# A change to a kernel

A Trainium2 kernel in Tile. Each change is traced through the code before it is run; then its result is given, and at the end why.

## The inputs

From the reference program:

~~~python
D_MODEL = 1024
BATCH = 1
SEQ = 512
DEPTH = 2
HEAD_DIM = 64
EPS = 1e-6
DA_HEADS = 4
DA_QK = HEAD_DIM
DA_V = 2 * HEAD_DIM
DA_WIDTH = DA_HEADS * DA_V
Q_BLOCK = 128
ROPE_THETA = 500000.0
ROT_DIM = HEAD_DIM // 4
SC_WIDTH = 256
SC_GROUPS = 4
CONV_W = 3
GLA_HEADS = 4
GLA_DK = 32
GLA_DV = 64
GLA_KW = GLA_HEADS * GLA_DK
GLA_VW = GLA_HEADS * GLA_DV
GLA_GATE_RANK = 16
GLA_GATE_TEMP = 16.0
GLA_CHUNK = 64
MIX_WIDTH = DA_WIDTH + SC_WIDTH + GLA_VW
IN_SIZES = (DA_HEADS * 2 * DA_QK, DA_HEADS * 2 * DA_QK, DA_WIDTH,
            SC_WIDTH, SC_WIDTH, SC_WIDTH,
            GLA_KW, GLA_KW, GLA_VW, GLA_VW, GLA_GATE_RANK)
IN_WIDTH = 3088
PEER_HEADS = 8
PEER_NKEYS = 128
PEER_EXPERTS = PEER_NKEYS * PEER_NKEYS
PEER_HALF = 128
PEER_QDIM = 2 * PEER_HALF
PEER_TOPK = 16
PEER_TOKEN_BLOCK = 128
kernel_name = "hymba_style_diffattn_shortconv_gla_peer"
_drawn_inputs = setup_inputs
def setup_inputs(seed: int = 0) -> dict:
    key = jax.random.key(seed)
    ks = jax.random.split(key, 24)
    f32 = jnp.float32
    L, D = DEPTH, D_MODEL
    nrm = lambda k, shape, s: jax.random.normal(k, shape, f32) * s
    return {
        "x": jax.random.normal(ks[0], (BATCH, SEQ, D), f32),
        "positions": jnp.broadcast_to(jnp.arange(SEQ, dtype=jnp.int32), (BATCH, SEQ)),
        "norm_mix": 1.0 + nrm(ks[1], (L, D), 0.02),
        "w_in": nrm(ks[2], (L, D, IN_WIDTH), D ** -0.5),
        "lam_q1": nrm(ks[3], (L, DA_QK), 0.1),
        "lam_k1": nrm(ks[4], (L, DA_QK), 0.1),
        "lam_q2": nrm(ks[5], (L, DA_QK), 0.1),
        "lam_k2": nrm(ks[6], (L, DA_QK), 0.1),
        "diff_norm": 1.0 + nrm(ks[7], (L, DA_V), 0.02),
        "conv_w": nrm(ks[8], (L, CONV_W, SC_WIDTH), CONV_W ** -0.5),
        "gla_w_gate2": nrm(ks[9], (L, GLA_GATE_RANK, GLA_KW), GLA_GATE_RANK ** -0.5),
        "gla_b_gate": nrm(ks[10], (L, GLA_KW), 0.1),
        "gla_norm": 1.0 + nrm(ks[11], (L, GLA_DV), 0.02),
        "w_out": nrm(ks[12], (L, MIX_WIDTH, D), MIX_WIDTH ** -0.5),
        "norm_ffn": 1.0 + nrm(ks[13], (L, D), 0.02),
        "peer_w_q": nrm(ks[14], (L, D, PEER_HEADS * PEER_QDIM), D ** -0.5),
        "peer_keys1": nrm(ks[15], (L, PEER_NKEYS, PEER_HALF), PEER_HALF ** -0.5),
        "peer_keys2": nrm(ks[16], (L, PEER_NKEYS, PEER_HALF), PEER_HALF ** -0.5),
        "peer_u": nrm(ks[17], (L, PEER_EXPERTS, D), D ** -0.5),
        "peer_v": nrm(ks[18], (L, PEER_EXPERTS, D), (PEER_HEADS * PEER_TOPK) ** -0.5),
        "norm_final": 1.0 + nrm(ks[19], (D,), 0.02),
    }
def setup_inputs(seed=0):
    import zlib
    import numpy as np
    out = dict(_drawn_inputs(seed))
    spreads = {}
    factors = {'diff_norm': 3.967,
     'gla_b_gate': 3.33,
     'gla_norm': 6.576,
     'norm_ffn': 7.18,
     'norm_final': 2.841}
    for name, (base, spread) in spreads.items():
        noise = np.random.default_rng([zlib.crc32(name.encode()), seed]).standard_normal(out[name].shape)
        drawn = base * np.exp(spread * noise) if base else spread * noise
        out[name] = __import__('jax').numpy.asarray(drawn.astype(out[name].dtype))
    for name, factor in factors.items():
        out[name] = (out[name] * factor).astype(out[name].dtype)
    return out
~~~

## The kernel

This version passes the check below. Parts that the changes do not touch are left out, as marked.

~~~python
import math
from contextlib import ExitStack
import concourse.bass as bass
import concourse.tile as tile
from concourse import mybir
F32 = mybir.dt.float32
F32R = mybir.dt.float32r
BF16 = mybir.dt.bfloat16
F16 = mybir.dt.float16
I32 = mybir.dt.int32
U32 = mybir.dt.uint32
AF = mybir.ActivationFunctionType
OP = mybir.AluOpType
AX = mybir.AxisListType
PSUM = bass.MemoryType.PSUM
DRAM = bass.MemoryType.DRAM
P = 128
T = 512
TB = T // P
D = 1024
KD = D // P
DEPTH = 2
EPS = 1e-6
NH = 8
NK = 16
# ... lines 26 to 37 stand in the diff
            1.0313385246263351e-05]
TWO_PI = [6.28125, 0.0019378662109375, -2.562999725341797e-06, 3.968374073792802e-09]
# ... lines 40 to 47 left out
class K:
    def __init__(self, ctx, tc, ins, out, taps=None):
        self.ctx, self.tc, self.nc = ctx, tc, tc.nc
        self.ins, self.out, self.taps = ins, out, taps or {}
    def tap(self, name, ap):
        if name in self.taps:
            self.nc.sync.dma_start(self.taps[name], ap)
    def mm3(self, ps, ah, al, bh, bl, first=True, last=True):
        mm = self.nc.tensor.matmul
        mm(ps, ah, bh, start=first, stop=False)
        mm(ps, ah, bl, start=False, stop=False)
        mm(ps, al, bh, start=False, stop=last)
    def split(self, hi, lo, src):
        self.nc.scalar.copy(hi, src)
        self.last = self.nc.vector.tensor_tensor(lo, src, hi.bitcast(F32), op=OP.subtract)
    def setup(self):
        nc, tc, ctx = self.nc, self.tc, self.ctx
        cp = self.cp = ctx.enter_context(tc.tile_pool(name="const", bufs=1))
        self.act = ctx.enter_context(tc.tile_pool(name="act", bufs=1))
        self.sm = ctx.enter_context(tc.tile_pool(name="small", bufs=4))
        self.psA = ctx.enter_context(tc.tile_pool(name="psA", bufs=4, space=PSUM))
        self.psB = ctx.enter_context(tc.tile_pool(name="psB", bufs=2, space=PSUM))
        self.psC = ctx.enter_context(tc.tile_pool(name="psC", bufs=2, space=PSUM))
        self.dr = ctx.enter_context(tc.tile_pool(name="dram", bufs=1, space=DRAM))
        self.x = cp.tile([P, TB, D], F32, name="x")
        nc.sync.dma_start(self.x, self.ins["x"].rearrange("(b p) d -> p b d", p=P))
        self.ident = cp.tile([P, P], F32, name="ident")
        nc.sync.dma_start(self.ident, self.ins["c_ident"])
        self.identb = cp.tile([P, P], BF16, name="identb")
        nc.scalar.copy(self.identb, self.ident)
        self.one = cp.tile([P, 1], F32, name="one")
        nc.vector.memset(self.one, 1.0)
        self.causal = cp.tile([P, P], BF16, name="causal")
        nc.gpsimd.memset(self.causal, 0.0)
        nc.gpsimd.affine_select(out=self.causal, in_=self.causal, compare_op=OP.is_ge, fill=-1.0e30,
                                base=0, pattern=[[-1, P]], channel_multiplier=1)
        self.starts = cp.tile([P, 16], F16, name="starts")
# ... lines 85 to 94 left out
    def rope_tables(self):
        nc, cp = self.nc, self.cp
        with self.tc.tile_pool(name="ropet", bufs=1) as rp:
# ... lines 98 to 122 left out
    def rsqrt(self, ss, n):
# ... lines 124 to 132 left out
        for _ in range(3):
            nc.vector.tensor_tensor(t, y, y, op=OP.mult)
            nc.vector.scalar_tensor_tensor(t, t, -0.5, v, op0=OP.mult, op1=OP.mult)
            nc.vector.scalar_tensor_tensor(y, t, 1.5, y, op0=OP.add, op1=OP.mult)
        return y
    def x_rstd(self, tb, pool):
        ss = self.sm.tile([P, 1], F32, tag="ss", name="ss")
        sq = pool.tile([P, D], F32, tag="sq", name="sq", bufs=1)
        self.nc.scalar.activation(sq, self.x[:, tb], AF.Square, accum_out=ss)
# ... lines 142 to 148 stand in the diff
                rstd = self.x_rstd(tb, np_)
                xn = keep if keep is not None and tb == TB - 1 else np_.tile([P, D], F32, tag="xn", name="xn", bufs=2)
                nc.vector.scalar_tensor_tensor(xn, self.x[:, tb], rstd, grow, op0=OP.mult, op1=OP.mult)
                for kk in range(0, KD, 4):
                    ps = self.psB.tile([P, 4, P], F32, tag="b", name="psn")
                    for i in range(4):
                        nc.tensor.transpose(ps[:, i], xn[:, (kk + i) * P:(kk + i + 1) * P], self.ident)
                    s = slice(tb * P, tb * P + P)
                    nc.scalar.copy(hi[:, kk:kk + 4, s], ps)
                    nc.vector.tensor_tensor(lo[:, kk:kk + 4, s], ps, hi[:, kk:kk + 4, s].bitcast(F32), op=OP.subtract)
    def new_act(self):
        hi = self.act.tile([P, KD, T], F32R, tag="ahi", name="ahi")
        lo = self.act.tile([P, KD, T], F32R, tag="alo", name="alo")
        return hi, lo
    def mixer(self, L):
# ... lines 164 to 170 stand in the diff
            qT = mp.tile([P, 4, T], F32, name="qT")
            kT = mp.tile([P, 4, T], F32, name="kT")
            va = mp.tile([P, TB, T], F32, name="va")
            z = mp.tile([P, 2, T + 2], F32, name="z")
            mgh = mp.tile([P, 2, T], F32R, name="mgh")
            mgl = mp.tile([P, 2, T], F32R, name="mgl")
            mch = mp.tile([P, 2, T], F32R, name="mch")
            mcl = mp.tile([P, 2, T], F32R, name="mcl")
# ... lines 179 to 188 stand in the diff
                sg = gp.tile([P, TB, 256], F32, name="sg")
                lr = gp.tile([16, T], F32, tag="ks", name="lr", bufs=2)
                def slab(c0, n):
                    w = max(n, P)
                    wh = wp.tile([P, KD, w], F32R, tag="wh", name="wh")
                    wl = wp.tile([P, KD, w], F32R, tag="wl", name="wl")
                    for kh in range(0, KD, 2):
                        raw = wp.tile([P, 2, w], F32, tag="wraw", name="wraw", bufs=3)
                        if n < w:
                            nc.vector.memset(raw, 0.0)
                        nc.sync.dma_start(raw[:, :, 0:n],
                                          ins["w_in"][L].rearrange("(k p) c -> p k c", p=P)[:, kh:kh + 2, c0:c0 + n])
                        self.split(wh[:, kh:kh + 2], wl[:, kh:kh + 2], raw)
                    return wh, wl
# ... lines 203 to 209 stand in the diff
                        yield j, ps
# ... lines 211 to 223 stand in the diff
                    if j == 0:
# ... lines 225 to 232 stand in the diff
                gdone = 0.0
                def fill(upto):
                    nonlocal gdone
                    while gdone < upto:
                        gdone += next(side, 1e9)
                fill(10)
# ... lines 239 to 259 stand in the diff
                                                       op0=OP.mult, op1=OP.add)
                    ys.append(y)
# ... lines 262 to 284 stand in the diff
                for k in range(0, KD, 2):
                    raw = op_.tile([P, 2, D], F32, tag="woraw", name="woraw", bufs=2)
# ... lines 287 to 295 stand in the diff
                    a, b = (mch, mcl) if k < 6 else (mgh, mgl)
# ... lines 297 to 303 stand in the diff
                                     k == korder[0], k == korder[-1])
# ... lines 305 to 314 stand in the diff
        nc.scalar.copy(t, ps.rearrange("p b (g d) -> p b g d", d=64))
        m = pool.tile([P, 4, 2, 4, 8], F32, tag="rm", name="rm")
        c = bc(self.cos[:, tbs], [[8, 2], [0, 4], [1, 8]])
        s = bc(self.sin[:, tbs], [[8, 2], [0, 4], [1, 8]])
        r1, r2 = t[:, :, :, 0:8], t[:, :, :, 8:16]
        nc.vector.tensor_tensor(m[:, 0], r1, c, op=OP.mult)
        nc.vector.tensor_tensor(m[:, 1], r2, s, op=OP.mult)
        nc.vector.tensor_tensor(m[:, 2], r1, s, op=OP.mult)
# ... lines 323 to 334 stand in the diff
        for m in range(2):
            r = slice(64 * m, 64 * m + 64)
            nc.scalar.copy(qz[r, :, m], qT[r, :, s])
        po = self.psB.tile([P, 4, P], F32, tag="b", name="po")
        for h in range(4):
            st = self.sm.tile([P, 8], F32, tag="st", name="st")
            pss = []
            for m in range(2):
                ps = self.psA.tile([P, T], F32, tag="a", name="pss")
                nc.tensor.matmul(ps[:, 0:nk], qz[:, h, m], kT[:, h, 0:nk], start=True, stop=False)
                nc.tensor.matmul(ps[:, tb * P:nk], self.identb, self.causal, start=False, stop=True)
                nc.vector.tensor_reduce(st[:, m:m + 1], ps[:, 0:nk], axis=AX.X, op=OP.max)
                pss.append(ps)
            nc.vector.tensor_scalar(st[:, 2:4], st[:, 0:2], -0.125, None, op0=OP.mult)
            e = ap.tile([P, 2, T], F32, tag="e", name="e")
            for m in range(2):
                nc.scalar.activation(e[:, m, 0:nk], pss[m][:, 0:nk], AF.Exp, bias=st[:, 2 + m:3 + m],
                                     scale=0.125, accum_out=st[:, 4 + m:5 + m])
            nc.vector.reciprocal(st[:, 6:8], st[:, 4:6])
            nc.vector.tensor_tensor(st[:, 7:8], st[:, 7:8], lam, op=OP.mult)
# ... lines 355 to 361 stand in the diff
            nc.scalar.copy(aT[:, 0:tb + 1], tr[:, 0:tb + 1])
# ... lines 363 to 372 stand in the diff
        nc.vector.tensor_reduce(ss, o, axis=AX.X, op=OP.add)
        rstd = self.rsqrt(ss, hd)
# ... lines 375 to 383 stand in the diff
        nc.vector.scalar_tensor_tensor(dl, tr, gain, dh.bitcast(F32), op0=OP.mult, op1=OP.subtract)
    def gla(self, L, gq, gk, gv, sg, lr, mgh, mgl, gp):
        nc, tc, ins = self.nc, self.tc, self.ins
        NC, C = 8, 64
        wg2 = gp.tile([16, P], F32, name="wg2")
        nc.sync.dma_start(wg2, ins["gla_w_gate2"][L])
        bgate = gp.tile([P, 1], F32, name="bgate")
        nc.sync.dma_start(bgate, ins["gla_b_gate"][L].rearrange("(p o) -> p o", o=1))
        ggain = gp.tile([P, 1], F32, name="ggain")
# ... lines 393 to 404 left out
        reset = gp.tile([P, T], F32, tag="ld", name="reset", bufs=2)
        nc.gpsimd.memset(reset, 1.0)
        nc.gpsimd.memset(reset.rearrange("p (n c) -> p n c", c=C)[:, :, 0:1], 0.0)
        def tmp(name):
            return gp.tile([P, T], F32, tag="tmp", name=name, bufs=2)
# ... lines 410 to 413 left out
        nc.scalar.activation(az, az, AF.Exp, scale=-1.0)
# ... lines 415 to 423 left out
        at = gp.tile([P, TB, 4, P], F32, name="at")
        nc.gpsimd.memset(at, 0.0)
        def level(li, s):
            if s:
                n = T // (2 * s)
                d = gp.tile([P, T], F32, tag="ld", name="ld", bufs=2)
# ... lines 430 to 432 left out
                nc.vector.tensor_tensor(dv[:, :, 0], r, bv[:, :, 0], op=OP.subtract)
                nc.vector.tensor_tensor(dv[:, :, 1], bv[:, :, 1], r, op=OP.subtract)
                nc.scalar.activation(d, d, AF.Exp)
                ks = gp.tile([P, T], F32, tag="ks", name="ks", bufs=2)
                qs = gp.tile([P, TB, 4, P], F32, tag="qs", name="qs", bufs=1)
                nc.vector.tensor_tensor(ks, gk, d, op=OP.mult)
                nc.vector.tensor_tensor(qs, qbm, bc(d, [[P, TB], [0, 4], [1, P]]), op=OP.mult)
# ... lines 440 to 446 stand in the diff
        levels = [(li, s) for li, s in enumerate((32, 16, 8, 4, 2, 1, 0))]
        level(*levels[0])
        yield 5
        dec = gp.tile([P, NC], F32, name="dec")
        nc.scalar.activation(dec, b3[:, :, C - 1:C].rearrange("p n o -> p (n o)"), AF.Exp)
        kd = tmp("kd")
        nc.vector.tensor_tensor(kd.rearrange("p (n c) -> p n c", c=C), bc(b[:, C - 1:T], [[C, NC], [0, C]]), b3,
# ... lines 454 to 460 stand in the diff
        nc.scalar.copy(kdT, trk)
        yield 3
        level(*levels[1])
        yield 6
        S = gp.tile([P, NC - 1, 256], F32, name="S")
# ... lines 466 to 488 left out
        for tb in range(TB):
            pg = self.psB.tile([P, 256], F32, tag="b", name="pg")
            t0 = tb * P
            if tb:
                nc.tensor.matmul(pg, qe[:, 0, t0:t0 + P], S[:, 2 * tb - 1], start=True, stop=False)
            nc.tensor.matmul(pg, qe[:, 1, t0:t0 + P], S[:, 2 * tb], start=(tb == 0), stop=False)
# ... lines 495 to 519 stand in the diff
            xg = pp.tile([P, D], F32, name="xg")
# ... lines 521 to 542 stand in the diff
            GL = pp.tile([P, TD], F16, name="GL")
            gat = pp.tile([P, P], F32, name="gat")
            idx = pp.tile([P, P], I32, name="idx")
# ... lines 546 to 552 stand in the diff
                                             in_offset=bass.IndirectOffsetOnAxis(ap=idx[:, k:k + 1], axis=0))
                return r
            def gathered():
                for k in range(P):
                    r = rows("u_rows", k)
                    sc = gp.tile([P, D], F32, tag="gscr", name="gscr", bufs=1)
                    nc.vector.scalar_tensor_tensor(sc, r, 1.0, xg, op0=OP.mult, op1=OP.mult, accum_out=hd[:, k:k + 1])
# ... lines 560 to 569 left out
            side = gathered()
            done = 0
            want = 0.0
            def tick(n):
                nonlocal done, want
                want += n
# ... lines 576 to 582 stand in the diff
                            yield from self.route(V12[3], I12[3], rp, gat, idx=idx, base=L * NCH * P)
                            yield None
                        if tb == TB - 1:
                            continue
                        gt = rp.tile([P, P], F32, tag="gt", name="gt")
                        yield from self.route(V12[tb], I12[tb], rp, gt, hk=(E1, E2, GH, GL), tb=tb)
                        for bt in range(P // TBAT):
# ... lines 590 to 598 stand in the diff
                        w = next(work, 1e9)
                        if w is None:
                            live = True
                        else:
# ... lines 603 to 661 stand in the diff
        nc.vector.max_index(i[:, 0:8], v[:, 0:8], s)
        nc.vector.match_replace(s, v[:, 0:8], s, NEG)
        nc.vector.max(v[:, 8:16], s)
        nc.vector.max_index(i[:, 8:16], v[:, 8:16], s)
    def route(self, V12, I12, rp, gate, hk=None, tb=0, idx=None, base=0):
        nc = self.nc
        cand = rp.tile([P, NH, NCAND], F32, tag="cand", name="cand")
# ... lines 669 to 683 left out
        gt = gate.rearrange("p (h k) -> p h k", h=NH)
# ... lines 685 to 687 left out
        nc.vector.tensor_reduce(zs, gt, axis=AX.X, op=OP.add)
        nc.vector.reciprocal(zs, zs)
        nc.vector.tensor_tensor(gt, gt, bc(zs, [[1, NH], [0, NK]]), op=OP.mult)
# ... lines 691 to 725 left out
        tr = self.psC.tile([P, 3, P], F32, tag="c", name="rtr2")
# ... lines 727 to 734 left out
    def gate_matrix(self, bt, E1, E2, GH, GL, G, hp):
        nc = self.nc
        stg = hp.tile([P, NCH, TBAT], F32, tag="stg", name="stg")
        for o in range(TBAT // OHT):
            t0 = bt * TBAT + o * OHT
# ... lines 740 to 751 left out
            for g in range(ng):
                ps = self.psA.tile([P, 4, P], F32, tag="a", name="psg")
# ... lines 754 to 757 left out
                nc.scalar.activation(stg[:, :, q:q + 4].rearrange("p e t -> p t e"), ps, AF.Copy, scale=1.0 / GSCALE)
# ... lines 759 to 765 stand in the diff
                rstd = self.x_rstd(tb, fp)
                y = fp.tile([P, D], F32, tag="fy", name="fy")
                nc.vector.scalar_tensor_tensor(y, self.x[:, tb], rstd, g, op0=OP.mult, op1=OP.mult)
                nc.sync.dma_start(self.out[tb * P:tb * P + P, :], y)
def trunk(tc, ins, out, taps=None, stages=None):
    with ExitStack() as ctx:
        k = K(ctx, tc, ins, out, taps)
        k.setup()
        for L in range(DEPTH):
            k.mixer(L)
            k.tap(f"xm{L}", k.x)
            if stages == "mixer":
                return
            k.peer(L)
            k.tap(f"xp{L}", k.x)
            if stages == "one":
                return
        k.final()
def lay_out(inputs):
    import numpy as np
    a = {n: np.asarray(v) for n, v in inputs.items()}
    L = DEPTH
    r = {}
    r["x"] = a["x"].reshape(T, D)
# ... lines 790 to 806 left out
def kernel(**inputs):
# ... lines 808 to 812 left out
    ins = {n[3:]: nc.dram_tensor(n, v.shape, mybir.dt.from_np(v.dtype), kind="ExternalInput").ap()
# ... lines 814 to 819 left out
~~~

## The check

Each version is built for the chip and then run in the instruction-level simulator with its race detector on. The run must end, and the outputs must be finite and agree with the reference within bounds. A version can fail by a data race, a semaphore race, a deadlock, NaN or inf, wrong values, a read of memory that it has not written, or a refusal by the build. The simulator fills memory that was never written with NaN and refuses most reads of bytes that still belong to an earlier tile. Tile gives a tile its slot at its first write; tiles of one tag take their slots in the order in which the code first writes them, while other ready work may be reordered; a deadlock over slots is found when the kernel is built.

## Change 1, to the kernel above

~~~diff
--- before.py
+++ after.py
@@ -26,12 +26,20 @@
 NCH = 128
 IN_W = 3088
 TD = 384
-NPRE = 72
+NPRE = 76
 NROW = 4
-RATE = (0.8, 3.0, 0.8)
+NVR = 3
+NHT = 4
+NW = 3
+NUR = 3
+NUW = 3
+LAG = 2
+GE = 8
+NG = 2
+RATE = (0.8, 2.8, 1.0)
 DVE_STEP = 2.6
-ROUTE_AT = 1
-TBAT = 32
+ROUTE_AT = 0
+TBAT = 16
 OHT = 16
 INV_FREQ = [1.0, 0.1939227432012558, 0.03760603070259094, 0.007292664609849453,
             0.0014142135623842478, 0.00027424818836152554, 5.3182957344688475e-05,
@@ -142,7 +150,7 @@
         return self.rsqrt(ss, D)
     def norm_T(self, gain, hi, lo, keep=None):
         nc = self.nc
-        with self.tc.tile_pool(name="normt", bufs=1) as np_:
+        with self.tc.tile_pool(name="normt", bufs=1, reuse_waits="tile") as np_:
             grow = np_.tile([P, D], F32, name="grow")
             nc.sync.dma_start(grow, gain.partition_broadcast(P))
             for tb in range(TB):
@@ -164,7 +172,7 @@
         nc, tc, ins = self.nc, self.tc, self.ins
         lam_init = 0.8 - 0.6 * math.exp(-0.3 * L)
         with ExitStack() as mc:
-            mp = mc.enter_context(tc.tile_pool(name="mix", bufs=1))
+            mp = mc.enter_context(tc.tile_pool(name="mix", bufs=1, reuse_waits="tile"))
             lamv = mp.tile([P, 4, 64], F32, name="lamv")
             dgain = mp.tile([P, 1], F32, name="dgain")
             cw = mp.tile([P, 2, 3], F32, name="cw")
@@ -179,10 +187,25 @@
             nc.vector.memset(z[:, :, 0:2], 0.0)
             hh, hl = self.new_act()
             self.norm_T(ins["norm_mix"][L:L + 1, :], hh, hl)
+            for i, n in enumerate(("lam_q1", "lam_k1", "lam_q2", "lam_k2")):
+                nc.sync.dma_start(lamv[:, i], ins[n][L:L + 1, :].partition_broadcast(P))
+            nc.sync.dma_start(dgain, ins["diff_norm"][L].rearrange("(p o) -> p o", o=1))
+            lt = mp.tile([P, 64], F32, name="lt")
+            ld = mp.tile([P, 2], F32, name="ld")
+            for i in range(2):
+                nc.vector.scalar_tensor_tensor(lt, lamv[:, 2 * i], 1.0, lamv[:, 2 * i + 1], op0=OP.mult,
+                                               op1=OP.mult, accum_out=ld[:, i:i + 1])
+            le = mp.tile([P, 2], F32, name="le")
+            nc.scalar.activation(le, ld, AF.Exp)
+            lam = mp.tile([P, 1], F32, name="lam")
+            nc.vector.tensor_tensor(lam, le[:, 0:1], le[:, 1:2], op=OP.subtract)
+            nc.vector.tensor_scalar(lam, lam, lam_init, None, op0=OP.add)
+            nc.vector.tensor_scalar(dgain, dgain, 1.0 - lam_init, None, op0=OP.mult)
             with ExitStack() as wc:
-                wp = wc.enter_context(tc.tile_pool(name="wpool", bufs=2))
-                qp = wc.enter_context(tc.tile_pool(name="qkn", bufs=2))
-                gp = wc.enter_context(tc.tile_pool(name="gla", bufs=1))
+                wp = wc.enter_context(tc.tile_pool(name="wpool", bufs=2, reuse_waits="tile"))
+                qp = wc.enter_context(tc.tile_pool(name="qkn", bufs=2, reuse_waits="tile"))
+                gc = wc.enter_context(ExitStack())
+                gp = gc.enter_context(tc.tile_pool(name="gla", bufs=1, side="right", reuse_waits="tile"))
                 gq = gp.tile([P, T], F32, name="gq")
                 gk = gp.tile([P, T], F32, name="gk")
                 gv = gp.tile([P, TB, 256], F32, name="gv")
@@ -203,7 +226,7 @@
                 def across(c0, n=256):
                     wh, wl = slab(c0, n)
                     for j in range(max(n, P) // P):
-                        ps = self.psA.tile([P, T], F32, tag="a", name="psp")
+                        ps = self.psC.tile([P, T], F32, tag="c", name="psp")
                         for k in range(KD):
                             self.mm3(ps, wh[:, k, j * P:j * P + P], wl[:, k, j * P:j * P + P], hh[:, k], hl[:, k],
                                      k == 0, k == KD - 1)
@@ -211,13 +234,15 @@
                 def down(c0):
                     wh, wl = slab(c0, 256)
                     for pr in range(TB // 2):
-                        ps = self.psA.tile([P, 2, 256], F32, tag="a", name="psp")
+                        ps = self.psC.tile([P, 2, 256], F32, tag="c", name="psp")
                         for i in range(2):
                             t0 = (2 * pr + i) * P
                             for k in range(KD):
                                 self.mm3(ps[:, i], hh[:, k, t0:t0 + P], hl[:, k, t0:t0 + P], wh[:, k], wl[:, k],
                                          k == 0, k == KD - 1)
                         yield slice(2 * pr, 2 * pr + 2), ps
+                for tbs, ps in down(2560):
+                    nc.scalar.copy(gv[:, tbs], ps)
                 for j, ps in across(3072, 16):
                     nc.scalar.copy(lr, ps[0:16])
                 for j, ps in across(2304):
@@ -225,8 +250,6 @@
                         nc.scalar.activation(gq, ps, AF.Copy, scale=32.0 ** -0.5)
                     else:
                         nc.scalar.copy(gk, ps)
-                for tbs, ps in down(2560):
-                    nc.scalar.copy(gv[:, tbs], ps)
                 for tbs, ps in down(2816):
                     nc.scalar.activation(sg[:, tbs], ps, AF.Silu)
                 side = self.gla(L, gq, gk, gv, sg, lr, mgh, mgl, gp)
@@ -239,21 +262,30 @@
                 for i in range(4):
                     for tbs, ps in down(256 * i):
                         self.rope_T(ps, (qT, kT)[i // 2], i % 2, tbs, qp)
-                    fill(10 + 8 * (i + 1))
+                    fill(10 + 10.5 * (i + 1))
                 for i in range(2):
                     for tbs, ps in down(1024 + 256 * i):
                         nc.scalar.copy(va[:, tbs, 256 * i:256 * i + 256], ps)
-                    fill(42 + 8 * (i + 1))
+                    fill(52 + 10.5 * (i + 1))
+                fill(1e9)
+                gc.close()
+                ap = mc.enter_context(tc.tile_pool(name="attn", bufs=2, side="right", reuse_waits="tile"))
+                qz = [ap.tile([P, 4, 2, P], F32, name=f"qz{i}", bufs=1) for i in range(2)]
+                for t in qz:
+                    nc.gpsimd.memset(t, 0.0)
+                heads = []
+                def attend(tb):
+                    heads.append(self.diff_attention(tb, qT, kT, va, qz[tb % 2], lam, ap))
+                attend(0)
                 for j, ps in across(2048):
                     nc.scalar.copy(z[:, j, 2:], ps)
-                fill(66)
+                attend(1)
                 for j, ps in across(1792):
                     nc.vector.tensor_tensor(z[:, j, 2:], ps, z[:, j, 2:], op=OP.mult)
-                fill(1e9)
                 nc.sync.dma_start(cw, ins["conv_w"][L])
                 ys = []
                 for j in range(2):
-                    y = gp.tile([P, T], F32, tag="ld", name="y", bufs=2)
+                    y = qp.tile([P, T], F32, tag="qkn", name="y", bufs=2)
                     nc.vector.tensor_scalar(y, z[:, j, 0:T], cw[:, j, 0:1], None, op0=OP.mult)
                     for w in (1, 2):
                         nc.vector.scalar_tensor_tensor(y, z[:, j, w:w + T], cw[:, j, w:w + 1], y,
@@ -262,23 +294,8 @@
                 for j, ps in across(1536):
                     nc.vector.tensor_tensor(ys[j], ys[j], ps, op=OP.mult)
                     self.split(mch[:, j], mcl[:, j], ys[j])
-            self.tap("qT", qT)
-            for i, n in enumerate(("lam_q1", "lam_k1", "lam_q2", "lam_k2")):
-                nc.sync.dma_start(lamv[:, i], ins[n][L:L + 1, :].partition_broadcast(P))
-            nc.sync.dma_start(dgain, ins["diff_norm"][L].rearrange("(p o) -> p o", o=1))
-            lt = mp.tile([P, 64], F32, name="lt")
-            ld = mp.tile([P, 2], F32, name="ld")
-            for i in range(2):
-                nc.vector.scalar_tensor_tensor(lt, lamv[:, 2 * i], 1.0, lamv[:, 2 * i + 1], op0=OP.mult,
-                                               op1=OP.mult, accum_out=ld[:, i:i + 1])
-            le = mp.tile([P, 2], F32, name="le")
-            nc.scalar.activation(le, ld, AF.Exp)
-            lam = mp.tile([P, 1], F32, name="lam")
-            nc.vector.tensor_tensor(lam, le[:, 0:1], le[:, 1:2], op=OP.subtract)
-            nc.vector.tensor_scalar(lam, lam, lam_init, None, op0=OP.add)
-            nc.vector.tensor_scalar(dgain, dgain, 1.0 - lam_init, None, op0=OP.mult)
             mh, ml = self.new_act()
-            with tc.tile_pool(name="wout", bufs=1) as op_, tc.tile_pool(name="attn", bufs=2) as ap:
+            with tc.tile_pool(name="wout", bufs=1, reuse_waits="tile") as op_:
                 wh = op_.tile([P, KD, D], F32R, name="woh")
                 wl = op_.tile([P, KD, D], F32R, name="wol")
                 korder = (6, 7, 4, 5, 0, 1, 2, 3)
@@ -287,9 +304,6 @@
                     nc.sync.dma_start(raw, ins["w_out"][L].rearrange("(k p) c -> p k c", p=P)[:, korder[k]:korder[k] + 2])
                     for i in range(2):
                         self.split(wh[:, korder[k] + i], wl[:, korder[k] + i], raw[:, i])
-                qz = [ap.tile([P, 4, 2, P], F32, name=f"qz{i}", bufs=1) for i in range(2)]
-                for t in qz:
-                    nc.gpsimd.memset(t, 0.0)
                 def chunk(k, s):
                     if k < 4:
                         return mh[:, k, s], ml[:, k, s]
@@ -297,7 +311,7 @@
                     return a[:, k % 2, s], b[:, k % 2, s]
                 def out_proj(tb):
                     for nh in range(2):
-                        ps = self.psA.tile([P, T], F32, tag="a", name="pso")
+                        ps = self.psC.tile([P, T], F32, tag="c", name="pso")
                         n = slice(nh * 512, nh * 512 + 512)
                         for k in korder:
                             self.mm3(ps, *chunk(k, slice(tb * P, tb * P + P)), wh[:, k, n], wl[:, k, n],
@@ -305,10 +319,12 @@
                         xs = self.x[:, tb, n]
                         nc.vector.tensor_tensor(xs, xs, ps, op=OP.add)
                 for tb in range(TB):
-                    self.diff_attention(tb, qT, kT, va, qz[tb % 2], lam, dgain, mh, ml, ap)
-                    if tb:
-                        out_proj(tb - 1)
-                out_proj(TB - 1)
+                    if tb > 1:
+                        attend(tb)
+                    t = slice(tb * P, tb * P + P)
+                    self.head_out(heads[tb], dgain, mh[:, 0:4, t], ml[:, 0:4, t])
+                for tb in range(TB):
+                    out_proj(tb)
     def rope_T(self, ps, dst, half, tbs, pool):
         nc = self.nc
         t = pool.tile([P, 2, 4, 64], F32, tag="qkn", name="qkn")
@@ -323,12 +339,12 @@
         nc.vector.tensor_tensor(m[:, 3], r2, c, op=OP.mult)
         nc.vector.tensor_tensor(r1, m[:, 0], m[:, 1], op=OP.subtract)
         nc.vector.tensor_tensor(r2, m[:, 2], m[:, 3], op=OP.add)
-        tr = self.psB.tile([P, 2, 2, P], F32, tag="b", name="rtr")
+        tr = self.psA.tile([P, 2, 2, P], F32, tag="a", name="rtr")
         for h in range(2):
             for b in range(2):
                 nc.tensor.transpose(tr[:, h, b], t[:, b, 2 * h:2 * h + 2, :], self.ident)
         nc.scalar.copy(dst[:, 2 * half:2 * half + 2, tbs.start * P:tbs.stop * P], tr.rearrange("p h b t -> p h (b t)"))
-    def diff_attention(self, tb, qT, kT, va, qz, lam, dgain, mh, ml, ap):
+    def diff_attention(self, tb, qT, kT, va, qz, lam, ap):
         nc = self.nc
         nk = (tb + 1) * P
         s = slice(tb * P, tb * P + P)
@@ -355,7 +371,7 @@
             nc.vector.tensor_scalar(e[:, 1, 0:nk], e[:, 1, 0:nk], st[:, 7:8], None, op0=OP.mult)
             nc.vector.scalar_tensor_tensor(e[:, 0, 0:nk], e[:, 0, 0:nk], st[:, 6:7], e[:, 1, 0:nk],
                                            op0=OP.mult, op1=OP.subtract)
-            tr = self.psC.tile([P, 4, P], F32, tag="c", name="atr")
+            tr = self.psB.tile([P, 4, P], F32, tag="b", name="atr")
             for kb in range(tb + 1):
                 nc.tensor.transpose(tr[:, kb], e[:, 0, kb * P:kb * P + P], self.ident)
             aT = ap.tile([P, 4, P], F32, tag="aT", name="aT")
@@ -363,10 +379,9 @@
             for kb in range(tb + 1):
                 nc.tensor.matmul(po[:, h], aT[:, kb], va[:, kb, h * P:h * P + P],
                                  start=(kb == 0), stop=(kb == tb))
-        self.head_norm(po, 4, P, ap, dgain, mh[:, 0:4, s], ml[:, 0:4, s])
-    def head_norm(self, po, nh, hd, pool, gain, dh, dl, gate=None):
+        return self.head_norm(po, 4, P, ap)
+    def head_norm(self, po, nh, hd, pool, gate=None):
         nc = self.nc
-        n = nh * hd
         o = pool.tile([P, nh, hd], F32, tag="ho", name="ho", bufs=2)
         ss = self.sm.tile([P, nh], F32, tag="hss", name="hss")
         nc.scalar.activation(o, po, AF.Square)
@@ -375,9 +390,11 @@
         nc.vector.tensor_tensor(o, po, bc(rstd, [[1, nh], [0, hd]]), op=OP.mult)
         if gate is not None:
             nc.vector.tensor_tensor(o, o, gate, op=OP.mult)
-        nt = n // P
-        tr = self.psC.tile([P, nt, P], F32, tag="c", name="htr")
-        of = o.rearrange("p h d -> p (h d)")
+        return o.rearrange("p h d -> p (h d)")
+    def head_out(self, of, gain, dh, dl):
+        nc = self.nc
+        nt = of.shape[1] // P
+        tr = self.psB.tile([P, nt, P], F32, tag="b", name="htr")
         for i in range(nt):
             nc.tensor.transpose(tr[:, i], of[:, i * P:i * P + P], self.ident)
         nc.scalar.activation(dh, tr, AF.Copy, scale=gain)
@@ -440,7 +457,7 @@
             else:
                 ks, qs = gk, qbm
             for tb in range(TB):
-                pst = self.psC.tile([P, 4, P], F32, tag="c", name="pst")
+                pst = self.psA.tile([P, 4, P], F32, tag="a", name="pst")
                 nc.tensor.matmul(pst, ks[:, tb * P:tb * P + P], qs[:, tb].rearrange("p h i -> p (h i)"),
                                  start=True, stop=True)
                 nc.vector.copy_predicated(at[:, tb], bc(lmask[:, li], [[0, 4], [1, P]]), pst)
@@ -454,7 +471,7 @@
                                 op=OP.subtract)
         nc.scalar.activation(kd, kd, AF.Exp)
         nc.vector.tensor_tensor(kd, kd, gk, op=OP.mult)
-        trk = self.psC.tile([P, TB, P], F32, tag="c", name="trk")
+        trk = self.psA.tile([P, TB, P], F32, tag="a", name="trk")
         for tb in range(TB):
             nc.tensor.transpose(trk[:, tb], kd[:, tb * P:tb * P + P], self.ident)
         kdT = gp.tile([P, TB, P], F32, name="kdT")
@@ -495,25 +512,18 @@
             for h in range(4):
                 nc.tensor.matmul(pg[:, 64 * h:64 * h + 64], at[:, tb, h], gv[:, tb, 64 * h:64 * h + 64],
                                  start=False, stop=(h == 3))
-            self.head_norm(pg.rearrange("p (h e) -> p h e", e=64), 4, 64, gp, ggain, mgh[:, :, t0:t0 + P],
-                           mgl[:, :, t0:t0 + P], gate=sg[:, tb].rearrange("p (h e) -> p h e", e=64))
+            of = self.head_norm(pg.rearrange("p (h e) -> p h e", e=64), 4, 64, gp,
+                                gate=sg[:, tb].rearrange("p (h e) -> p h e", e=64))
+            self.head_out(of, ggain, mgh[:, :, t0:t0 + P], mgl[:, :, t0:t0 + P])
             yield 4
-    def load_split(self, src):
-        nc = self.nc
-        raw = self.up.tile([P, KD, P], F32, tag="uraw", name="uraw", bufs=3)
-        nc.sync.dma_start(raw, src)
-        h = self.up.tile([P, KD, P], F32R, tag="uh", name="uh", bufs=2)
-        l = self.up.tile([P, KD, P], F32R, tag="ul", name="ul", bufs=2)
-        self.split(h, l, raw)
-        return h, l
     def peer(self, L):
         nc, tc, ins = self.nc, self.tc, self.ins
         G = self.dr.tile([TD // TBAT, P, NCH, TBAT], F32, tag="G", name="G")
         H = self.dr.tile([NPRE, P, TD], F32, tag="H", name="H")
         xh, xl = self.new_act()
         with ExitStack() as pc:
-            self.up = pc.enter_context(tc.tile_pool(name="ustream", bufs=2))
-            pp = pc.enter_context(tc.tile_pool(name="peer", bufs=1))
+            self.up = pc.enter_context(tc.tile_pool(name="ustream", bufs=2, reuse_waits="tile"))
+            pp = pc.enter_context(tc.tile_pool(name="peer", bufs=1, reuse_waits="tile"))
             keys = pp.tile([P, 2, P], F32, name="keys")
             nc.sync.dma_start(keys[:, 0], ins["peer_keys1"][L])
             nc.sync.dma_start(keys[:, 1], ins["peer_keys2"][L])
@@ -521,22 +531,69 @@
             self.norm_T(ins["norm_ffn"][L:L + 1, :], xh, xl, xg)
             V12 = [pp.tile([P, 2, NH, NK], F32, name=f"V12_{tb}") for tb in range(TB)]
             I12 = [pp.tile([P, 2, NH, NK], U32, name=f"I12_{tb}") for tb in range(TB)]
-            with tc.tile_pool(name="qtop", bufs=2) as qp:
-                for h in range(NH):
-                    for w in range(2):
-                        wh, wl = self.load_split(ins["peer_w_q"][L, 2 * h + w])
-                        ps = self.psA.tile([P, T], F32, tag="a", name="psq")
-                        for k in range(KD):
-                            self.mm3(ps, wh[:, k], wl[:, k], xh[:, k], xl[:, k], k == 0, k == KD - 1)
-                        qt = qp.tile([P, T], F32, tag="qt", name="qt")
-                        nc.scalar.copy(qt, ps)
-                        pss = self.psC.tile([P, TB, P], F32, tag="c", name="pss2")
-                        for tb in range(TB):
-                            nc.tensor.matmul(pss[:, tb], qt[:, tb * P:tb * P + P], keys[:, w], start=True, stop=True)
-                        sc = qp.tile([P, TB, P], F32, tag="sc", name="sc")
-                        nc.scalar.copy(sc, pss)
-                        for tb in range(TB):
-                            self.top16(sc[:, tb], V12[tb][:, w, h], I12[tb][:, w, h])
+            pin = tc.keep_in_program_order
+            gt, us, uw, vs, vw, hs, ws = {}, {}, {}, {}, {}, {}, {}
+            NQ = 2 * NH
+            def load_u(c):
+                if c < NCH:
+                    us[c] = self.up.tile([P, KD, P], F32, tag="uraw", name="uraw", bufs=NUR)
+                    pin(nc.sync.dma_start(us[c], ins["peer_u"][L, c] if c >= 0 else ins["peer_w_q"][L, c + NQ]))
+            def split(hi, lo, src, pin=pin):
+                pin(nc.scalar.copy(hi, src))
+                self.last = pin(nc.vector.tensor_tensor(lo, src, hi.bitcast(F32), op=OP.subtract))
+                return hi, lo
+            def split_u(c, pin=pin):
+                if c < NCH:
+                    uw[c] = split(self.up.tile([P, KD, P], F32R, tag="uh", name="uh", bufs=NUW),
+                                  self.up.tile([P, KD, P], F32R, tag="ul", name="ul", bufs=NUW), us.pop(c), pin)
+            def hidden(c, pin=pin):
+                uh, ul = uw.pop(c)
+                ps = self.psB.tile([P, TD], F32, tag="b", name="psh")
+                for k in range(KD):
+                    self.mm3(ps, uh[:, k], ul[:, k], xh[:, k, 0:TD], xl[:, k, 0:TD], k == 0, k == KD - 1)
+                hs[c] = self.up.tile([P, TD], F32, tag="ht", name="ht", bufs=NHT)
+                pin(nc.scalar.activation(hs[c], ps, AF.Gelu))
+            free = lambda i: i
+            qp = pc.enter_context(tc.tile_pool(name="qtop", bufs=2, reuse_waits="tile"))
+            scores = {}
+            def query(j, ps):
+                w = j % 2
+                qt = qp.tile([P, T], F32, tag="qt", name="qt", bufs=1)
+                nc.scalar.copy(qt, ps)
+                pss = self.psC.tile([P, TB, P], F32, tag="c", name="pss2")
+                for tb in range(TB):
+                    nc.tensor.matmul(pss[:, tb], qt[:, tb * P:tb * P + P], keys[:, w], start=True, stop=True)
+                scores[j] = qp.tile([P, TB, P], F32, tag="sc", name="sc")
+                nc.scalar.copy(scores[j], pss)
+            def best(j):
+                sc = scores.pop(j)
+                for tb in range(TB):
+                    self.top16(sc[:, tb], V12[tb][:, j % 2, j // 2], I12[tb][:, j % 2, j // 2])
+            def qmm(j, ps, n):
+                wh, wl = uw[j - NQ]
+                for k in range(KD):
+                    self.mm3(ps[:, n], wh[:, k], wl[:, k], xh[:, k, n], xl[:, k, n], k == 0, k == KD - 1)
+            for j in range(3):
+                load_u(j - NQ)
+            split_u(-NQ, free)
+            split_u(1 - NQ, free)
+            first = [self.psA.tile([P, T], F32, tag="a", name="psq") for _ in range(2)]
+            for j in range(2):
+                qmm(j, first[j], slice(0, T // 2))
+            for j in range(NQ):
+                load_u(j + 3 - NQ)
+                if j:
+                    split_u(j + 1 - NQ, free)
+                if j < 2:
+                    ps = first[j]
+                    qmm(j, ps, slice(T // 2, T))
+                else:
+                    ps = self.psA.tile([P, T], F32, tag="a", name="psq")
+                    qmm(j, ps, slice(0, T))
+                del uw[j - NQ]
+                query(j, ps)
+                if j:
+                    best(j - 1)
             E1 = pp.tile([P, TD], F16, name="E1")
             E2 = pp.tile([P, TD], F16, name="E2")
             GH = pp.tile([P, TD], F16, name="GH")
@@ -546,7 +603,7 @@
             hd = pp.tile([P, P], F32, name="hd")
             wk = pp.tile([P, P], F32, name="wk")
             yacc = pp.tile([P, D], F32, name="yacc")
-            gp = pc.enter_context(tc.tile_pool(name="gather", bufs=1))
+            gp = pc.enter_context(tc.tile_pool(name="gather", bufs=1, reuse_waits="tile"))
             def rows(name, k):
                 r = gp.tile([P, D], F32, tag="row", name="row", bufs=NROW)
                 nc.gpsimd.indirect_dma_start(out=r, out_offset=None, in_=ins[name],
@@ -576,7 +633,7 @@
                 with tc.issue_after(self.last.ins):
                     while done < want and next(side, 0) is None:
                         done += 1
-            with tc.tile_pool(name="route", bufs=1) as rp, tc.tile_pool(name="onehot", bufs=2) as hp:
+            with tc.tile_pool(name="route", bufs=1, reuse_waits="tile") as rp, tc.tile_pool(name="onehot", bufs=2, reuse_waits="tile") as hp:
                 def routing():
                     for tb in range(TB):
                         if tb == ROUTE_AT:
@@ -590,9 +647,14 @@
                             yield from self.gate_matrix(tb * (P // TBAT) + bt, E1, E2, GH, GL, G, hp)
                 work = routing()
                 spent, live = 0.0, False
-                for c in range(NPRE):
-                    ht = self.expert_in(L, c, xh, xl)
-                    nc.scalar.dma_start(H[c], ht)
+                for c in range(NPRE + LAG):
+                    load_u(c + 3)
+                    split_u(c + 1, free)
+                    hidden(c, free)
+                    if c == 0:
+                        best(NQ - 1)
+                    if c < NPRE:
+                        nc.scalar.dma_start(H[c], hs.pop(c))
                     if live:
                         tick(RATE[0])
                     while spent < DVE_STEP * (c + 1):
@@ -603,59 +665,64 @@
                             spent += w
                 for w in work:
                     print("leftover routing", w)
-            vp = pc.enter_context(tc.tile_pool(name="vstream", bufs=1))
+            vp = pc.enter_context(tc.tile_pool(name="vstream", bufs=1, reuse_waits="tile"))
             pvs = [self.psA.tile([P, 512], F32, tag="a", name=f"pv{i}") for i in range(4)]
             pvs += [self.psC.tile([P, 512], F32, tag="c", name=f"pv{i}") for i in (4, 5)]
             order = list(range(NPRE, NCH)) + list(range(NPRE))
-            gt = {}
-            def make_w(c):
-                gi = c // 4
-                if gi not in gt:
-                    g = vp.tile([P, TD // TBAT, 4, TBAT], F32, tag="g", name="g", bufs=3)
-                    nc.sync.dma_start(g, G[:, :, 4 * gi:4 * gi + 4, :].rearrange("b p c t -> p b c t"))
-                    gt[gi] = g
-                if c >= NPRE:
-                    ht = self.expert_in(L, c, xh, xl)
-                else:
-                    ht = self.up.tile([P, TD], F32, tag="ht", name="ht", bufs=3)
-                    nc.sync.dma_start(ht, H[c])
+            def load_v(c):
+                vs[c] = vp.tile([P, D], F32, tag="vraw", name="vraw", bufs=NVR)
+                pin(nc.sync.dma_start(vs[c], ins["v_rows"][(L * NCH + c) * P:(L * NCH + c + 1) * P, :]))
+            def load_g(c):
+                if c // GE not in gt:
+                    g = vp.tile([P, TD // TBAT, GE, TBAT], F32, tag="g", name="g", bufs=NG)
+                    pin(nc.sync.dma_start(g, G[:, :, c // GE * GE:c // GE * GE + GE, :].rearrange("b p c t -> p b c t")))
+                    gt[c // GE] = g
+                if c < NPRE:
+                    hs[c] = self.up.tile([P, TD], F32, tag="ht", name="ht", bufs=NHT)
+                    pin(nc.sync.dma_start(hs[c], H[c]))
+            def split_v(c):
+                vw[c] = split(vp.tile([P, D], F32R, tag="vh", name="vh", bufs=2),
+                              vp.tile([P, D], F32R, tag="vl", name="vl", bufs=2), vs.pop(c))
+            def weights(c):
+                ht = hs.pop(c)
                 htv = ht.rearrange("p (b t) -> p b t", t=TBAT)
-                nc.vector.tensor_tensor(htv, htv, gt[gi][:, :, c % 4], op=OP.mult)
-                wh = vp.tile([P, TD], F32R, tag="wh", name="wh", bufs=3)
-                wl = vp.tile([P, TD], F32R, tag="wl", name="wl", bufs=3)
-                self.split(wh, wl, ht)
-                return wh, wl
-            nxt = make_w(order[0])
+                pin(nc.vector.tensor_tensor(htv, htv, gt[c // GE][:, :, c % GE], op=OP.mult))
+                ws[c] = split(vp.tile([P, TD], F32R, tag="wh", name="wh", bufs=NW),
+                              vp.tile([P, TD], F32R, tag="wl", name="wl", bufs=NW), ht)
+            def at(f, i):
+                if i < NCH:
+                    f(order[i])
+            NF = NCH - NPRE
+            for i in range(3):
+                at(load_v, i)
+                at(load_g, i)
+            at(split_v, 0)
+            at(weights, 0)
             for i, c in enumerate(order):
-                wh, wl = nxt
-                raw = vp.tile([P, D], F32, tag="vraw", name="vraw", bufs=3)
-                nc.sync.dma_start(raw, ins["v_rows"][(L * NCH + c) * P:(L * NCH + c + 1) * P, :])
-                vh = vp.tile([P, D], F32R, tag="vh", name="vh", bufs=2)
-                vl = vp.tile([P, D], F32R, tag="vl", name="vl", bufs=2)
-                self.split(vh, vl, raw)
-                if i + 1 < NCH:
-                    nxt = make_w(order[i + 1])
+                rate = RATE[1] if c >= NPRE else RATE[2]
+                load_u(NPRE + i + LAG + 3)
+                at(load_v, i + 3)
+                at(load_g, i + 3)
+                split_u(NPRE + i + LAG + 1)
+                at(split_v, i + 1)
+                if i + LAG < NF:
+                    hidden(order[i + LAG])
+                tick(rate / 2)
+                at(weights, i + 1)
+                wh, wl = ws.pop(c)
+                vh, vl = vw.pop(c)
                 for tb in range(TD // P):
                     s = slice(tb * P, tb * P + P)
                     for half in range(2):
                         n = slice(half * 512, half * 512 + 512)
                         self.mm3(pvs[tb * 2 + half], wh[:, s], wl[:, s], vh[:, n], vl[:, n], i == 0, i == NCH - 1)
-                tick(RATE[1] if c >= NPRE else RATE[2])
+                tick(rate / 2)
             for _ in side:
                 pass
             nc.vector.tensor_tensor(self.x[:, 3], self.x[:, 3], yacc, op=OP.add)
             for i in range(6):
                 xs = self.x[:, i // 2, (i % 2) * 512:(i % 2) * 512 + 512]
                 nc.vector.tensor_tensor(xs, xs, pvs[i], op=OP.add)
-    def expert_in(self, L, c, xh, xl):
-        nc = self.nc
-        uh, ul = self.load_split(self.ins["peer_u"][L, c])
-        ps = self.psB.tile([P, TD], F32, tag="b", name="psh")
-        for k in range(KD):
-            self.mm3(ps, uh[:, k], ul[:, k], xh[:, k, 0:TD], xl[:, k, 0:TD], k == 0, k == KD - 1)
-        ht = self.up.tile([P, TD], F32, tag="ht", name="ht", bufs=3)
-        nc.scalar.activation(ht, ps, AF.Gelu)
-        return ht
     def top16(self, s, v, i):
         nc = self.nc
         nc.vector.max(v[:, 0:8], s)
@@ -759,7 +826,7 @@
         nc.scalar.dma_start(G[bt], stg)
     def final(self):
         nc, tc = self.nc, self.tc
-        with tc.tile_pool(name="fin", bufs=2) as fp:
+        with tc.tile_pool(name="fin", bufs=2, reuse_waits="tile") as fp:
             g = fp.tile([P, D], F32, tag="fg", name="fg", bufs=1)
             nc.sync.dma_start(g, self.ins["norm_final"].rearrange("(o d) -> o d", o=1).partition_broadcast(P))
             for tb in range(TB):
~~~

### Trace

1. The diff, in order:
 - Constants: NPRE 76, TBAT 16, ROUTE_AT 0, and new ring sizes.
 - Pools gain `reuse_waits="tile"`.
 - Mixer: the lambda block moves up. `gla` moves to the right side and closes early, and `attn` opens there. Projections move to psC, `rtr`/`pst`/`trk` to psA, and `atr`/`htr` to psB. `y` moves to tag `qkn`. `head_norm` is split into `head_norm` and `head_out`.
 - Peer: `load_split` and `expert_in` go. `load_u`, `split_u`, `hidden`, `query` and `best` arrive, with two query products done in halves.
 - Second loop: `load_v`, `load_g`, `split_v` and `weights` run ahead, with g tiles of 8 chunks (GE) in 2 slots (NG).

2. Lambda block. `lamv` and `dgain` are DMA-written, then `lt`, `ld`, `le`, `lam` follow in dataflow order, all before `attend(0)`. `dgain` is scaled before `head_out` reads it. Every name has its writer first.

3. Early close of `gla`. Does anything still use `gp` after `gc.close()`? `fill(1e9)` drains `side` first. `y` now comes from `qp`, tag `qkn`, [128,512] F32 = 2048 B, the same size as rope's `t`. Two `y` are live in two slots, and the rope tiles are finished. `mgh`/`mgl` live in `mp`. Closed.

4. PSUM in attention. psB has 2 slots. First writes run `atr`(h=0), `po`, `atr`(h=1), and so on. `po` lives across four heads; does this wedge? Slots come from a free pool, so `po` holds one and each `atr` takes the other after the scalar copy to `aT` and its release. For a slot, the next attention waits for `head_norm` of the previous one, which reads `po`, or for the reads of `htr` in a `head_out` written in between; neither needs anything later. No cycle.

5. `heads`. `ho` has bufs=2. `attend(0)` and `attend(1)` fill both. `head_out(heads[0])` and `head_out(heads[1])` precede `attend(2)` in the code, and `heads[2]` is read before `attend(3)` needs a third slot. `mh`/`ml` columns 0:4 are written for every `tb` before the `out_proj` loop. The slices match the old `s`. `of.shape[1]` is 512 or 256, so nt is 4 or 2, as before.

6. Query rings. Preloads are c=-16,-15,-14, and splits are -16,-15. At j=0, `load_u(-13)` takes the slot freed by split -16. At j=1, `load_u(-12)` follows split -15, and split -14 runs. At j=15, `load_u(2)` and `split_u(0)`. `peer_w_q[L, c+16]` gives index j=2h+w, and `best` uses j%2 and j//2, matching. `sc` holds j-1 and j in two slots. `best(15)` is written at c=0 before the first `next(work)`, so V12 is complete before `route`.

7. Halved products. Does the second half's start destroy the first in the same bank? Columns 0:256 complete all 24 matmuls, then 256:512 starts. The Trainium skill's PSUM page says a first matmul clears bits over the whole bank but not data, so finished columns survive. `query` reads after both. The two `first` tiles occupy two of four psA slots. Closed.

8. Hidden rings. Pre-loop c=0: load 3, split 1, hidden 0. Last, c=77: load 80, split 78, hidden 77; `hs[76]` and `hs[77]` remain because only c<76 is stored to H. Second loop i=0: load 81, split 79, hidden `order[2]`=78. i=49: hidden 127, the last, since 51<52; its split was at i=48 and its load at i=46. The sequence has no gap.

9. `ht`, 4 slots, at the switch. Order of first writes: 49, 50, then at i=49 order index 52 (H[0]) and 51, then 53 at i=50. The fifth takes the slot of index 49, consumed by `weights` at i=48. Index 55 at i=52 takes that of 51, consumed at i=50. All releases precede. H[c] is written on the scalar DMA queue and read on sync through one DRAM tile, which Tile tracks.

10. g tiles. `order` starts at 76, and 76//8=9, so group 9 (72..79) loads first. At the end c=72..75 again find 9 in `gt`, which is never emptied, so the first tile is read again at trips 123..126. Is it overwritten by then? A tile's release depends on all its accessors, including those late reads, so group 9 keeps its slot and its columns 0..3 hold chunks 72..75. The data would be right.

11. That leaves one slot for groups 10..15 and 0..8. Does it lock? `load_g(88)` comes at i=9 and needs `weights(87)` at i=10. That product needs `hs[87]` (hidden at i=9, loaded at i=6) and group 10; vector ahead of it needs v of `order[11]`, loaded at i=8, and u 89, loaded at i=8. None waits behind the blocked sync DMA. Later, `load_g(8)` at i=57 needs `weights(7)` at i=58, whose `ht` was loaded at i=56. No cycle if pinned order holds per engine; a pin across engines would make one, and its definition is not printed. This stalls sync but ends.

12. Other rings. `vraw`: three preloaded, and index i+3 takes the slot split at i-1. `vh`/`vl`: i+1 waits for the matmuls of i-1. `wh`/`wl` have three. pvs hold four psA and two psC banks; hidden uses psB only, and routing has ended.

13. Space in the last phase, bytes: printed const 17408, act 32768, ustream 43008, peer 22528, qtop 6144, gather 20480, vstream 62464; total 204800 = 200 KiB. About 208 KiB is usable, leaving 8 KiB for left-out constants and small tiles, which the printed shapes suggest are small. G has 24 batches of 16 tokens; `P // TBAT`=8, times three blocks is 24, and `TBAT // OHT`=1.

14. Weighing. The riskiest access is the late reread of group 9's g tile. Release after all accessors closes the stale-data side, and the one-slot walk of step 11 finds no cycle. Remaining risks are a build deadlock over that slot, then space. The forecast is a pass with moderate confidence.

Verdict before the run: it passes the check (chance of passing: 64 in 100).

### Result

The version deadlocked.

~~~text
DeadlockException: Deadlock detected!
Tile g_12475 (needed by I-12476, InstDMACopy from kernel.py::678) is waiting for a slot of tag 'g' (without tag= or offset=, a tile's tag is its name) of pool 'vstream' (bufs=2); all of that tag's slots are held by g_11868, g_8648.
Tile row_12597 (needed by I-12600, InstDMACopy from kernel.py::609) is waiting for a slot of tag 'row' (without tag= or offset=, a tile's tag is its name) of pool 'gather' (bufs=4); all of that tag's slots are held by row_12538, row_12543, row_12556, row_12584.
If the tiles on a line above must be live at the same time, raise bufs= for their tag or give some of them another tag.
  line 883, in kernel: with tile.TileContext(nc) as tc:
~~~

## Trying a fix

`g_12475` lacks a 'g' slot; `g_11868` and `g_8648` hold both. By code order these are likely groups 0, 15 and 9. `gt` is never emptied, so group 9 stays live for chunks 72..75. At i=49 `load_g(0)` needs group 15's slot, freed by `weights(127)` at i=50. That reads the 'ht' tile of `hidden(127)`, whose first write must follow that of `hs[0]`; the pinned `hs[0]` DMA stands behind the blocked g DMA: a cycle. `row_12597` likely waits behind the stalled vector work. The single persistent `gt` entry, with NG = 2, set it off. Group 9 can release early and reload. A third slot costs 12288 bytes, bringing the trace's total to 212 KiB, so dropping finished entries is preferable.

~~~diff
--- before.py
+++ after.py
@@ -688,4 +688,6 @@
                 htv = ht.rearrange("p (b t) -> p b t", t=TBAT)
                 pin(nc.vector.tensor_tensor(htv, htv, gt[c // GE][:, :, c % GE], op=OP.mult))
+                if c % GE == GE - 1:
+                    del gt[c // GE]
                 ws[c] = split(vp.tile([P, TD], F32R, tag="wh", name="wh", bufs=NW),
                               vp.tile([P, TD], F32R, tag="wl", name="wl", bufs=NW), ht)
~~~

Group 9 is released after `weights(79)` at i=2 and reloaded for chunk 72 at i=121. Group 0 at i=49 then takes group 14's slot, last read by `weights(119)` at i=42, so the cycle opens. The reload takes group 7's slot, last read at i=114. Space is unchanged. The remaining risk is a later fault in left-out gather code that this deadlock hid. Chance of passing: 83 in 100.

The patched version passed the check.

The pass confirms that releasing group 9 early opens the cycle, and bears out the forecast; the patched version was not run on a chip. The patch cures the fault and keeps NPRE=76, GE=8 and NG=2. It gives up one resident tile: group 9 is read from G twice. Calling `hidden` before `load_g` in a trip is another place to mend, which no run tested.

## Why change 1 failed

Two rules decide it. By the check's description, tiles of one tag are first written in code order. By the name `tc.keep_in_program_order`, whose definition is not printed, a pinned DMA cannot pass the one pinned before it on its queue. Together they let a wait for a `g` slot hold up the `ht` ring.

Before the change, groups of 4 divided NPRE=72, so no `g` tile was read on both sides of the split. There were three `g` slots, and these loads carried no pin.

On a chip. The build stops while the instructions are being ordered, so no program exists and nothing reaches a chip.

The trace in hindsight. Step 11 went wrong. It walked `load_g(88)` at i=9 and `load_g(8)` at i=57, then concluded "No cycle if pinned order holds per engine". It skipped `load_g(0)` at i=49, the one group change where the load switches from g alone to g plus H.

Its test, "None waits behind the blocked sync DMA", holds at i=9 but not at i=49.

Step 9 had already listed the order, "at i=49 order index 52 (H[0]) and 51". It checked only slot releases, "All releases precede", and never asked what delays the H[0] DMA. The line `pin(nc.sync.dma_start(hs[c], H[c]))`, after the g DMA inside `load_g`, together with `load_g` preceding `hidden` in the trip, showed it.

Step 10 rightly found that group 9 keeps its slot. Step 14 named "a build deadlock over that slot" as a remaining risk but did not follow it. The patched version ends that long hold after `weights(79)`.

To carry over. When a loop prefetches into several tagged rings from one pinned queue, walk every trip where the source of a ring changes. There, join the slot waits of one ring to the first-write order of the other. Check too whether a group size divides the split point, because a straddling group that stays cached holds its slot until its last read.
